# A change to a kernel

A Trainium2 kernel in raw Bass. Each change is traced through the code before it is run; then its result is given, and at the end why.

## The inputs

From the reference program:

~~~python
D_MODEL = 1024
BATCH = 1
SEQ = 256
DEPTH = 2
GLA_HEADS = 4
GLA_DK = 64
GLA_DV = 128
GLA_RANK = 16
GLA_TAU = 16.0
GLA_CHUNK = 64
DIFF_HEADS = 4
DIFF_DH = 64
DIFF_DV = 2 * DIFF_DH
Q_BLOCK = 128
A_QK = GLA_HEADS * GLA_DK
A_V = GLA_HEADS * GLA_DV
B_QK = DIFF_HEADS * 2 * DIFF_DH
B_V = DIFF_HEADS * DIFF_DV
EVEN_IN = 2 * A_QK + 2 * A_V + GLA_RANK + 2 * B_QK + B_V
EVEN_MIX = A_V + B_V
DIL_PATTERNS = ((128, 1), (512, 4), (2048, 16))
DIL_GROUPS = 3
DIL_HEADS = 4
DIL_DH = 128
ODD_IN = DIL_GROUPS * 3 * DIL_HEADS * DIL_DH
ODD_MIX = DIL_HEADS * DIL_DH
D_FF = 2816
CONV_W = 3
EPS = 1e-6
N_EVEN = (DEPTH + 1) // 2
N_ODD = DEPTH // 2
HEAD_DIM = 64
D_MIX = D_MODEL
DN_HEADS = 6
DN_WIDTH = DN_HEADS * HEAD_DIM
FX_HEADS = 6
FX_WIDTH = FX_HEADS * HEAD_DIM
POOL_GROUPS = 4
POOL_WIDTH = D_MIX - DN_WIDTH - FX_WIDTH
POOL_GROUP_DIM = POOL_WIDTH // POOL_GROUPS
POOL_WINDOWS = (2, 4, 8, 16)
CONV_WIDTH = 4
DN_CHUNK = 64
FX_BLOCK = 128
N_EXPERTS = 8
TOP_K = 2
def setup_inputs(seed=0):
    out = dict(first_inputs(seed))
    for name, value in second_inputs(seed + 1).items():
        if name != "x":
            out[name + "_2"] = value
    return out
def setup_inputs(seed=0):
    import zlib
    import numpy as np
    out = dict(_drawn_inputs(seed))
    spreads = {}
    factors = {'ev_gla_gain': 4.326,
     'ev_dq_gain': 3.449,
     'ev_dk_gain': 3.798,
     'ev_lq1': 3.946,
     'ev_lk1': 8.0,
     'ev_diff_gain': 3.469,
     'od_q_gain': 8.0,
     'od_k_gain': 8.0,
     'ffn_conv_b': 4.644,
     'dn_onorm_2': 4.983,
     'fx_qnorm_2': 7.998,
     'fx_knorm_2': 8.0,
     'ev_lk2': 3.254,
     'pool_scale_2': 4.501,
     'norm2_2': 3.708}
    for name, (base, spread) in spreads.items():
        noise = np.random.default_rng([zlib.crc32(name.encode()), seed]).standard_normal(out[name].shape)
        drawn = base * np.exp(spread * noise) if base else spread * noise
        out[name] = __import__('jax').numpy.asarray(drawn.astype(out[name].dtype))
    for name, factor in factors.items():
        out[name] = (out[name] * factor).astype(out[name].dtype)
    return out
~~~

## The kernel

This version passes the check below. Parts that the changes do not touch are left out, as marked.

~~~python
import numpy as np
P = 128
S = 256
NT = S // P
D = 1024
KC = D // P
TW = 256
RING = 6
RAW = 3
SPLIT = 3
HALF = 1024
EPS = 1e-6
NEG = -1e30
D_FF, D_FFE, N_EXP = 2816, 1536, 8
G_FFN = D_FF // TW
G_EXP = D_FFE // TW
# ... lines 17 to 31 left out
SIZES = [("ev_in", EV_IN), ("ev_out", EV_OUT), ("ffn0", 3 * G_FFN), ("od_in", OD_IN), ("od_out", OD_OUT),
         ("ffn1", 3 * G_FFN), ("m0_in", M2_IN), ("m0_out", M2_OUT), ("ffn2", 3 * G_FFN), ("m1_in", M2_IN),
# ... lines 34 to 62 left out
def constants():
# ... lines 64 to 89 left out
    for b in (1, 2, 4, 8, 16, 32):
        lo, hi = (pc, fc) if b == 1 else (fc, pc)
        off.append((hi // (2 * b) == lo // (2 * b)) & (hi % (2 * b) >= b) & (lo % (2 * b) < b))
# ... lines 93 to 98 left out
        for tt in range(2):
            src = tt * P + np.arange(P)[:, None]
            dst = np.arange(256)[None, :]
            pool[:, tt, g] = ((dst - src >= 0) & (dst - src < w)) / np.minimum(dst + 1, w) - (src == dst)
    put("pool", pool)
    put("before", np.broadcast_to((np.arange(8)[None, :] < np.arange(8)[:, None]).reshape(1, 64), (P, 64)))
    put("earlier", p < f)
    put("iota", np.broadcast_to(f, (P, P)))
    return c
def build(nc, w_dram, x_dram, prm_dram, cst_dram, out_dram, stop=None):
    import concourse.bass as bass
    from concourse import mybir
    F32 = mybir.dt.float32
    F32R = mybir.dt.float32r
    ALU = mybir.AluOpType
    ACT = mybir.ActivationFunctionType
    AX = mybir.AxisListType
    ADD, SUB, MUL, MAX, MIN = ALU.add, ALU.subtract, ALU.mult, ALU.max, ALU.min
    X = nc.alloc_sbuf_tensor("X", [P, NT, D], F32)
    HN = nc.alloc_sbuf_tensor("HN", [P, NT, D], F32)
    HT = nc.alloc_sbuf_tensor("HT", [P, KC, S], F32)
    ht_at = nc.sbuf_base - 4 * KC * S
    HTL = nc.alloc_sbuf_tensor("HTL", [P, KC, S], F32R)
    htl_at = nc.sbuf_base - 4 * KC * S
    W = nc.alloc_sbuf_tensor("W", [P, RING, KC * TW], F32)
    mw_at = nc.sbuf_base - 4 * (RING - RAW) * KC * TW
    PR = nc.alloc_sbuf_tensor("PR", [P, N_PRM], F32)
    CS = nc.alloc_sbuf_tensor("CS", [P, N_CST], F32)
    cs_at = nc.sbuf_base - 4 * N_CST
    MX = nc.alloc_sbuf_tensor("MX", [P, N_MX], F32)
    mx_at = nc.sbuf_base - 4 * N_MX
    ST_ = nc.alloc_sbuf_tensor("STAT", [P, 640], F32)
    ARENA_N = 21632
    ROWS = {m: nc.dram_tensor(f"rows_{m}", (3, 6, S), F32, kind="Internal").ap() for m in ("m0", "m1")}
    ROWC = {m: nc.dram_tensor(f"rowc_{m}", (4, 6, CH), F32, kind="Internal").ap() for m in ("m0", "m1")}
    AR = nc.alloc_sbuf_tensor("ARENA", [P, ARENA_N], F32)
    arena_at = nc.sbuf_base - 4 * ARENA_N
    HTH = nc.alloc_sbuf_tensor_at("HTH", [P, KC, S], F32R, offset=ht_at)
    MWH = nc.alloc_sbuf_tensor_at("MWH", [P, SPLIT, HALF], F32R, offset=mw_at)
    MWL = nc.alloc_sbuf_tensor_at("MWL", [P, SPLIT, HALF], F32R, offset=mw_at + 4 * SPLIT * HALF)
    assert 2 * SPLIT * HALF <= (RING - RAW) * KC * TW
    ff_n = 4 * 2 * 512
    gh_n, wh_n = 2 * 512, SPLIT * KC * TW
    assert ff_n + 2 * gh_n + 2 * wh_n <= ARENA_N
    GHH = nc.alloc_sbuf_tensor_at("GHH", [P, 2, 2, S], F32R, offset=arena_at + 4 * ff_n)
# ... lines 144 to 149 stand in the diff
    SELR = nc.alloc_sbuf_tensor_at("SELR", [P, NT, N_EXP, P], F32R, offset=arena_at)
    moe_hi_at = [dead_at, ht_at, arena_at]
    moe_lo_at = [dead_at + 4 * TILE_N, htl_at, arena_at + 4 * TILE_N]
    EWH = [nc.alloc_sbuf_tensor_at(f"EWH{k}", [P, TILE_N], F32R, offset=o) for k, o in enumerate(moe_hi_at)]
    EWL = [nc.alloc_sbuf_tensor_at(f"EWL{k}", [P, TILE_N], F32R, offset=o) for k, o in enumerate(moe_lo_at)]
    moe_at = arena_at + 4 * 2 * TILE_N
    GRH = nc.alloc_sbuf_tensor_at("GRH", [P, 2, 256], F32R, offset=moe_at)
    GRL = nc.alloc_sbuf_tensor_at("GRL", [P, 2, 256], F32R, offset=moe_at + 4 * gr_n)
    XH = nc.alloc_sbuf_tensor_at("XH", [P, 2, KC, P], F32R, offset=moe_at + 4 * 2 * gr_n)
    XL = nc.alloc_sbuf_tensor_at("XL", [P, 2, KC, P], F32R, offset=moe_at + 4 * (2 * gr_n + xs_n))
    HNH = nc.alloc_sbuf_tensor_at("HNH", [P, NT, D], F32R, offset=moe_lo_at[2])
    HNL = [nc.alloc_sbuf_tensor_at(f"HNL{t}", [P, D], F32R, offset=moe_at + 4 * (2 * gr_n + t * xs_n + KC * P)) for t in range(NT)]
    assert sel_n == TILE_N and NT * D == TILE_N
    GS = nc.alloc_sbuf_tensor_at("GS", [P, S], F32R, offset=moe_at + 4 * (2 * gr_n + 2 * xs_n))
    moe_n = 2 * TILE_N + 2 * gr_n + 2 * xs_n + S
    sel_at = -(-mx_at // 32) * 32
    YH = nc.alloc_sbuf_tensor_at("YH", [P, D], F32R, offset=sel_at)
    YL = [nc.alloc_sbuf_tensor_at(f"YL{k}", [P, D // 2], F32R, offset=o) for k, o in enumerate((sel_at + 4 * D, dead_at + 8 * TILE_N))]
    assert sel_at + 6 * D <= mx_at + 4 * N_MX and dead_at + 8 * TILE_N + 2 * D <= cs_at + 4 * CST["before"][0]
    PS = [nc.alloc_psum_tensor(f"PS{b}", [P, 512], F32) for b in range(8)]
    def prm(name):
        o, w = PRM[name]
        return PR[:, o:o + w]
    def cst(name):
        o, w = CST[name]
        return CS[:, o:o + w]
    class Carve:
        def __init__(self):
            self.at = 0
        def __call__(self, n):
            self.at += n
            assert self.at <= ARENA_N, self.at
            return AR[:, self.at - n:self.at]
    class Stats:
        at = 0
        @classmethod
        def get(cls, n):
            cls.at += n
            assert cls.at <= 640, cls.at
            return ST_[:, cls.at - n:cls.at]
    Stats.at = 0
    ident, ones, blk64 = cst("ident"), cst("ones")[:, 0:P], cst("blk64")
    eps, one, half1 = cst("eps"), cst("one"), cst("half")
    sems = {}
    def sem(name):
        if name not in sems:
            sems[name] = nc.alloc_semaphore(name)
        return sems[name]
# ... lines 198 to 221 left out
    def await_full(eng, key):
        eng.wait_ge(uses[key][2], uses[key][3])
    def release(ins, key):
        ins.then_inc(free[uses[key][0]], 1)
    def await_free_of(eng, key):
        eng.wait_ge(free[uses[key][0]], uses[key][1] + 1)
# ... lines 228 to 251 left out
    def plan_out_t(name, chunks, rot):
        for j in range((chunks + 1) // 2):
            rot((name, "oT", j))
    def plan_even():
# ... lines 256 to 259 left out
        for key in [("ev", "la"), ("ev", "kwT"), ("ev", "att", 0), ("ev", "att", 1), ("ev", "ss", 0), ("ev", "ss", 1), *scores(0), *scores(1),
                    ("ev", "kv", 0), ("ev", "kv", 1), ("ev", "kv", 2), ("evd", "t", 0, 0), ("ev", "ss", 2), ("ev", "o", 0),
                    ("evd", "t", 1, 0), ("ev", "o", 1), ("ev", "ss", 3), *scores(2), *scores(3), ("ev", "oT", 0), ("ev", "oT", 1),
                    ("evd", "o", 0), ("evd", "o", 1), ("evd", "t", 2, 0), ("evd", "t", 3, 0)]:
            rot(key)
        plan(("ev", "oT", 2), 7)
        plan(("ev", "oT", 3), 4)
        plan_y("ev", BASE["ev_out"] + EV_OUT - 1)
    def plan_odd():
        t0 = BASE["od_in"]
        rot = Rot([0, 1, 2, 3, 4, 5, 6, 7])
        for g in range(3):
            for j in range(4):
                rot(("od", "qk", g, j), t0 + 6 * g + j)
# ... lines 274 to 298 left out
    def plan_m2(m):
# ... lines 300 to 336 left out
        pair("qk")
# ... lines 338 to 359 left out
        for j in range(4):
            rot((m, "oT", j))
# ... lines 362 to 389 left out
    order = [("norm", 0), ("even",), ("norm", 1), ("ffn", "ffn0", G_FFN, "conv"),
             ("norm", 2), ("odd",), ("norm", 3), ("ffn", "ffn1", G_FFN, "conv"),
# ... lines 392 to 395 left out
    for st in order:
        if st[0] == "norm":
            plan_norm(st[1])
        elif st[0] == "even":
            plan_even()
        elif st[0] == "odd":
            plan_odd()
        elif st[0] == "m2":
            plan_m2(st[1])
        elif st[0] == "router":
            plan(("router", "logits"), 4)
            for b in range(4):
                plan(("y", moe_name[0], b), b)
            plan(("router", "place"), 7)
        elif st[0] == "moe":
            for p in range(PASSES):
                plan_moe(p)
        else:
            plan_ffn(st[1], st[2])
    n_tiles = N_TILES
    last_stage = order[-1]
    if stop is not None and last_stage[0] != "moe":
        n_tiles = {"even": BASE["ffn0"], "odd": BASE["ffn1"]}.get(last_stage[0])
        if n_tiles is None:
            names = [n for n, _ in SIZES]
            if last_stage[0] == "m2":
                n_tiles = BASE[last_stage[1] + "_out"] + M2_OUT
            elif last_stage[0] == "ffn":
                k = names.index(last_stage[1])
                n_tiles = BASE[names[k]] + SIZES[k][1]
    def v3(ap, a):
        return ap.rearrange("p (a b) -> p a b", a=a)
    class NS:
        pass
    ev = NS()
    a = Carve()
    ev.arT = a(256)
    ev.T1, ev.MN, ev.B, ev.EB, ev.ENB, ev.EW, ev.QD, ev.KD, ev.KW = [a(512) for _ in range(9)]
    ev.KWT = v3(a(512), 2)
    ev.V = v3(a(1024), 2)
    ev.GG = v3(a(1024), 2)
    ev.ATT = v3(a(1024), 8)
    ev.ST = a(3 * 512).rearrange("p (n c r v) -> p n c r v", n=3, c=2, r=2)
    ev.SQ = v3(a(1024), 2)
    ev.RS = v3(a(1024), 2)
    ev.QK = a(2048).rearrange("p (j c t) -> p j c t", j=4, c=2)
    ev.BV = v3(a(1024), 2)
    ev.SM = a(2 * 384).rearrange("p (u g k) -> p u g k", u=2, g=1)
    ev.EX = a(4 * 384).rearrange("p (u g k) -> p u g k", u=4, g=1)
    ev.OSQ = v3(a(1024), 2)
    ev.WC = a(2 * 384).rearrange("p (u g k) -> p u g k", u=2, g=1)
    ev.PT = a(2 * 384).rearrange("p (u g k) -> p u g k", u=2, g=1)
# ... lines 448 to 459 stand in the diff
    Yf = a(9 * 256)
    m2.Y = v3(Yf, 9)
    QKNf = a(6 * 256)
    m2.QKN = v3(QKNf, 6)
    m2.QD = v3(a(768), 3)
    KBf = a(768)
    m2.KB = v3(KBf, 3)
    m2.EGB = v3(a(768), 3)
    m2.KBG = v3(a(768), 2)
    m2.KDEC = v3(a(768), 2)
    m2.VB = v3(a(768), 2)
    m2.FQK = v3(a(1536), 6)
    m2.FV = v3(a(768), 2)
    m2.ZG = v3(a(768), 2)
    m2.DEC = quad(a(768))
    m2.ATQ = m2.DEC
    m2.AT = quad(a(768))
    m2.OF = quad(a(768))
    m2.M1 = quad(a(768))
    m2.UI, m2.DI = quad(MX[:, 0:768]), quad(MX[:, 768:1536])
    m2.MB = a(2304).rearrange("p (h k) -> p h k", h=6)
    m2.S = a(768).rearrange("p (b c v) -> p b c v", b=2, c=3)
    m2.SQ = v3(a(1024), 2)
    m2.RS = v3(a(1024), 2)
    m2.XP = v3(a(512), 2)
    m2.PX = v3(a(512), 2)
    m2.OSQ = v3(Yf[:, 1536:2304], 2)
    m2.ROW = HN[0:8, 0, :].rearrange("p (r t) -> p r t", t=256)
    m2.ROW2 = HN[0:8, 1, :].rearrange("p (r t) -> p r t", t=256)
    m2.WT = Yf[:, 0:768].rearrange("p (c t) -> p c t", c=3)
    m2.UU = Yf[:, 768:1536].rearrange("p (t n) -> p t n", t=2)
    m2.SM = QKNf[:, 0:768].rearrange("p (u k) -> p u k", u=2)
    m2.PT = QKNf[:, 768:1536].rearrange("p (u k) -> p u k", u=2)
    m2.EX = KBf.rearrange("p (u k) -> p u k", u=2)
    ff = NS()
    a = Carve()
    ff.GH = a(2 * 512).rearrange("p (b c t) -> p b c t", b=2, c=2)
    ff.SG = a(2 * 512).rearrange("p (b c t) -> p b c t", b=2, c=2)
    ff.YG = a(2 * 512).rearrange("p (b c t) -> p b c t", b=2, c=2)
    ff.YV = a(2 * 512).rearrange("p (b c t) -> p b c t", b=2, c=2)
    mo = NS()
    a = Carve()
    a(moe_n)
    mo.GH = a(2 * 256).rearrange("p (b n) -> p b n", b=2)
# ... lines 504 to 538 left out
    for st in order:
        if st[0] == "norm":
            resid_of[st[1]] = prev
        elif st[0] != "router":
            prev = y_names.get(st[0], st[1] if len(st) > 1 else st[0])
    last_resid = prev
    ffn_of_norm = {1: "ffn0", 3: "ffn1", 5: "ffn2"}
    mixer_of_norm = {0: "ev", 2: "od", 4: "m0", 6: "m1"}
    norm_after = {"ev": 1, "ffn0": 2, "od": 3, "ffn1": 4, "m0": 5, "ffn2": 6, "m1": 7}
    prev_mixer = {"ffn0": "ev", "ffn1": "od", "ffn2": "m0"}
# ... lines 549 to 566 left out
    half_used = sem("half_used")
# ... lines 568 to 574 left out
    hi_done, lo_done = sem("hi_done"), sem("lo_done")
# ... lines 576 to 656 left out
    def _(pool):
# ... lines 658 to 691 left out
        for st in order:
            if st == ("norm", 0):
                late_constants()
            elif st[0] == "m2":
                mixer2(st[1])
    @block.tensor
    def _(pe):
# ... lines 699 to 730 left out
        def in_channel_half(name, j, key, hf, units=2):
# ... lines 732 to 736 left out
            for c in range(units):
                for k in range(KC // 2):
                    if j == 0 and c == 0:
                        await_chunk(n, 4 * hf + k)
                    o = k * TW + c * P
# ... lines 742 to 744 left out
        def in_token_half(name, j, key, hf):
# ... lines 746 to 749 left out
            for tt in range(NT):
                for k in range(KC // 2):
                    ins = products(bank(key)[:, tt * 256:(tt + 1) * 256], False, name, h, slice(k * TW, (k + 1) * TW), 4 * hf + k,
# ... lines 753 to 800 left out
        def transposed(name, j, chunks):
            key = (name, "oT", j)
# ... lines 803 to 830 left out
        def even():
# ... lines 832 to 869 left out
            def gla_state(n):
# ... lines 871 to 875 left out
                for c in range(2):
                    ins = mm(bank(key)[:, c * 256:(c + 1) * 256], ev.KWT[half[n % 2], n // 2, c * P:(c + 1) * P],
                             ev.V[half[n % 2], n // 2, c * 256:(c + 1) * 256], start=True, stop=True)
                done(ins, key)
            def gla_out(t):
# ... lines 881 to 884 left out
                for h in range(4):
                    mm(bank(key)[:, h * P:(h + 1) * P], ev.ATT[:, 4 * (h % 2) + 2 * t + h // 2, :], ev.V[:, t, h * P:(h + 1) * P],
# ... lines 887 to 949 left out
            for j in range(2):
                await_free_of(pe, ("ev", "oT", j))
# ... lines 952 to 962 left out
            for j in range(2, 4):
                await_free_of(pe, ("ev", "oT", j))
# ... lines 965 to 967 left out
        def odd():
# ... lines 969 to 971 left out
            def scores(h):
                for g in range(3):
                    await_free_of(pe, ("od", "qk", g, h // 2))
                    await_free_of(pe, ("od", "qk", g, 2 + h // 2))
# ... lines 976 to 988 left out
            def values(h):
                key = ("od", "o", h)
                claim(pe, key)
                for g in range(3):
                    await_free_of(pe, ("od", "v", g, h // 2))
                    await_free_of(pe, ("od", "t", h, g))
                    for kt in range(NT):
                        ins = mm(bank(key)[:, kt * P:256], od.V[:, g, kt, h * P:(h + 1) * P], od.PT[:, h % 2, g, kt * 256:256 + kt * P],
# ... lines 997 to 1016 left out
            for g in range(3):
                for j in range(4):
                    in_channel("od", 6 * g + j, ("od", "qk", g, j))
# ... lines 1020 to 1045 left out
        def mixer2(m, l):
# ... lines 1047 to 1231 left out
            def qk():
                pe.wait_ge(sem(m + "_nu"), 4)
                within_chunks("qk", m2.QKN[:, 3:6])
# ... lines 1235 to 1237 left out
            between = {3: [(sums_of, 0)], 4: [(sums_of, 1)], 5: [(kk,)], 6: [(step_m, 1), (keys_turned,)],
                       7: [(step_m, 2)], 8: [(step_m, 3), (sums_of, 2)], 9: [(step_m, 4), (sums_of, 4), (values_turned,)],
                       10: [(step_m, 5), (sums_of, 5), (sums_of, 6)], 11: [(qk,), (corrected_values,), (scores_0,)]}
# ... lines 1241 to 1259 left out
            for r in range(2):
                await_free_of(pe, (m, "qk", r))
# ... lines 1262 to 1288 left out
            for j in range(2):
                await_free_of(pe, (m, "oT", j))
# ... lines 1291 to 1293 left out
            for j in range(2, 4):
                await_free_of(pe, (m, "oT", j))
# ... lines 1296 to 1443 left out
        def ffn(name, groups, kind):
# ... lines 1445 to 1448 left out
            def up(gs, i, first=False):
                for half in range(2):
# ... lines 1451 to 1456 left out
                    for c in range(2):
                        for kk in range(KC):
                            if first and half == 0 and c == 0:
                                await_chunk({"ffn0": 1, "ffn1": 3, "ffn2": 5}[name], kk)
                            o = kk * TW + c * P
# ... lines 1462 to 1501 left out
        for st in order:
            if st[0] == "norm":
                norm(st[1])
            elif st[0] == "even":
                even()
            elif st[0] == "odd":
                odd()
            elif st[0] == "m2":
                mixer2(*st[1:])
            elif st[0] == "router":
                router()
            elif st[0] == "moe":
# ... lines 1514 to 1519 left out
    def _(act):
# ... lines 1521 to 1532 left out
        def norm(n):
# ... lines 1534 to 1545 left out
                    ins = A(HN[:, t, cols], X[:, t, cols], ACT.Square, scale=D ** -0.5, accum_out=part)
                    if h == 0:
                        link(ins)
                        mark(A(part, part, ACT.Identity, bias=eps))
                link(ins)
                rs = st_rs[:, t:t + 1]
                link(A(rs, part, ACT.Ln, bias=st_ss[:, 2 * t:2 * t + 1]))
                A(rs, rs, ACT.Exp, scale=-0.5).then_inc(sem("rstd"), 1)
            g = prm("norm")
            if n == 0:
                feed(n)(0)
            if n == 7:
                normed_hi(0)
            if n < 7:
                for c in range(KC):
                    b, k = norm_place(c)
                    if k == 0:
                        await_full(act, ("norm", n, b))
                    else:
                        act.wait_ge(sem("ht_lo"), 4 * n + b + 1)
                    if n == 0 and c == 4:
                        feed(n)(1)
                    A(HTH[:, c, :], bank(("norm", n, b))[:, k * 256:(k + 1) * 256], ACT.Copy,
                      scale=g[:, n * KC + c:n * KC + c + 1]).then_inc(sem("ht_hi"), 1)
                if n == 0:
                    feed(n)(SPLIT - 1)
                if n in ffn_of_norm:
                    act.preload_act_table(ACT.Silu)
                    for k in range(EARLY, SPLIT):
                        hi(ffn_of_norm[n], k, 0)
                return
            for b in range(2):
                key = ("norm", n, b)
                await_full(act, key)
                for k, c in enumerate(NORM_CHUNKS[b]):
                    ins = A(HT[:, c, :], bank(key)[:, k * 256:(k + 1) * 256], ACT.Copy, scale=g[:, n * KC + c:n * KC + c + 1])
                release(ins, key)
            normed_hi(1)
        def normed_hi(t):
            act.wait_ge(sem("hn"), 2 * (7 * NT + t) + 2)
            A(HNH[:, t, :], HN[:, t, :], ACT.Copy).then_inc(sem("hn_hi"), 1)
        def hi(name, j, i):
            t = BASE[name] + j
            await_raw(act, t, 2 * i)
# ... lines 1590 to 1596 stand in the diff
            for k in range(EARLY if n in ffn_of_norm else 0):
                hi(ffn_of_norm[n], k, 0)
        def hi_half(name, h):
            t0 = BASE[name + "_in"]
            await_raw(act, t0 + h // 2)
            if h >= SPLIT:
                u = h - SPLIT
                if u % 2:
                    act.wait_ge(w_used, t0 + u // 2 + 1)
                else:
                    act.wait_ge(half_used, firsts_before[name] + u // 2 + 1)
            A(MWH[:, h % SPLIT, :], half_ap(name, h), ACT.Copy).then_inc(hi_done, 1)
        feeders = {n: Feeder(name, hi_half) for n, name in mixer_of_norm.items()}
        feed = feeders.get
        def squares(src, sq, name):
            A(sq, src, ACT.Square).then_inc(sem(name), 1)
        def rsqrt(key, rs, name, scale, o=0, w=512):
            await_full(act, key)
            release(A(rs[:, o:o + w], bank(key)[:, o:o + w], ACT.Ln, scale=scale, bias=eps), key)
            await_free_of(act, key)
            A(rs[:, o:o + w], rs[:, o:o + w], ACT.Exp, scale=-0.5).then_inc(sem(name), 1)
        def attn_step(i, name, heads, groups, combine, SM, EX, PT, parts="et"):
            if i < heads and "e" in parts:
                for c in range(combine):
                    u = i * combine + c
                    act.wait_ge(sem(name + "_mx"), u + 1)
                    if i >= 2 and c == 0:
                        if combine == 1:
                            for g in range(groups):
                                await_full(act, (name, "t", i - 2, g))
                        else:
                            act.wait_ge(sem(name + "_w"), i - 1)
                    b = u % (2 * combine)
                    for n, sl in enumerate((slice(0, P), slice(P, 384))):
                        j = 2 * u + n
                        ins = A(EX[:, b, :, sl], SM[:, u % 2, :, sl], ACT.Exp, bias=st_mx[:, j:j + 1],
                                accum_out=st_sum[:, j:j + 1])
                    ins.then_inc(sem(name + "_e"), 1)
            if i >= 1 and "t" in parts:
                for g in range(groups):
                    key = (name, "t", i - 1, g)
                    await_full(act, key)
                    release(A(PT[:, (i - 1) % 2, g, :], bank(key)[:, 0:384], ACT.Copy), key)
        def attn(*args):
# ... lines 1641 to 1654 left out
        def out_T(name, j):
            key = (name, "oT", j)
            await_full(act, key)
            out_hi(A(HTH[:, 2 * j:2 * j + 2, :].rearrange("p a b -> p (a b)"), bank(key)[:, :], ACT.Copy))
        def m2_out_T(m, j):
            key = (m, "oT", j)
# ... lines 1661 to 1666 left out
        def even():
# ... lines 1668 to 1745 left out
            copy_half(ev.V, ("ev", "av0"), 0)
# ... lines 1747 to 1749 left out
            copy_half(ev.V, ("ev", "av1"), 1)
# ... lines 1751 to 1782 left out
            ffn_ahead("ev")
        def odd():
            fd = feed(2)
            fd(3)
            k = 0
            def value(g, j):
                await_full(act, ("od", "v", g, j))
                copy_half(od.V[:, g], ("od", "v", g, j), j)
            def exps(h):
                attn_step(h, "od", 4, 3, 1, od.SM, od.EX, od.PT, "e")
            def turned(h):
                attn_step(h + 1, "od", 4, 3, 1, od.SM, od.EX, od.PT, "t")
            def out_hi_of(h):
                await_full(act, ("od", "o", h))
                out_hi(A(HTH[:, h, :], bank(("od", "o", h))[:, 0:256], ACT.Copy))
            for g in range(3):
                for j in range(4):
                    key = ("od", "qk", g, j)
                    await_full(act, key)
                    fd(2 * (6 * g + j) + 4)
                    if k >= 2:
                        await_full(act, ("od", "ss", (k - 2) // 4, (k - 2) % 4))
                    squares(bank(key)[:, :], od.SQ[:, k % 2, :], "od_sq")
                    if j:
                        od_scale(k - 1)
                    fd(2 * (6 * g + j) + 5)
                    k += 1
                if g == 2:
                    break
                for j in range(2):
                    await_full(act, ("od", "v", g, j))
                    fd(2 * (6 * g + 4 + j) + 4)
                    value(g, j)
                    if j == 0:
                        od_scale(k - 1)
                    fd(2 * (6 * g + 4 + j) + 5)
            exps(0)
            value(2, 0)
            od_scale(11)
            fd(37)
            exps(1)
            turned(0)
            value(2, 1)
            out_hi_of(0)
            fd(38)
            turned(1)
# ... lines 1829 to 1840 stand in the diff
            rsqrt(("od", "ss", k // 4, k % 4), od.RS[:, k % 2, :], "od_rs", 1.0 / 128)
        def mixer2(m, l):
            fd = feed(4 + 2 * l)
            fd(3)
            key = (m, "in", 7)
            ra = sem(m + "_ra")
            await_full(act, key)
            fd(4)
            abf = bank(key)[:, 256:512]
            RA, RX, RC, RF = [m2.ROW2[0:6, r, :] for r in range(4)]
            BT = m2.ROW[0:6, 2, :]
            A(RX, abf[0:6, :], ACT.Copy)
            link(A(RA, abf[0:6, :], ACT.Abs, bias=prm(f"dtb{l}")[0:6, :]))
            link(A(RA, RA, ACT.Exp, scale=-1.0))
            A(RA, RA, ACT.Ln, bias=one[0:6, :]).then_inc(ra, 1)
            A(BT, abf[32:38, :], ACT.Copy).then_inc(ra, 1)
            link(A(RC, abf[64:70, :], ACT.Copy))
            link(A(RF, RC, ACT.Abs, bias=prm(f"fb{l}")[0:6, :]))
            link(A(RF, RF, ACT.Exp, scale=-1.0))
            A(RF, RF, ACT.Ln, bias=one[0:6, :]).then_inc(ra, 1)
            taps = v3(prm(f"dnconv{l}"), 9)
            def square_of(k):
                j = M2_SUM_ORDER[k]
                if k >= 2:
                    await_full(act, (m, "ss", M2_SUM_ORDER[k - 2]))
                hv = M2_SUM_HALVES[j]
                o, w = 256 * hv[0], 256 * len(hv)
                src = m2.Y[:, 2 * j:2 * j + 2, :].rearrange("p a b -> p (a b)") if j < 3 else bank((m, "in", j))[:, :]
                squares(src[:, o:o + w], m2.SQ[:, k % 2, o:o + w], m + "_sq")
            def scale_of(k):
                j = M2_SUM_ORDER[k]
                if k >= 2:
                    act.wait_ge(sem(m + "_nu"), k - 1)
                hv = M2_SUM_HALVES[j]
                rsqrt((m, "ss", j), m2.RS[:, k % 2, :], m + "_rs", 1.0 if j < 3 else 1.0 / 64, 256 * hv[0], 256 * len(hv))
            def beta():
                act.preload_act_table(ACT.Silu)
                act.wait_ge(ra, 3)
                link(A(BT, BT, ACT.Tanh, scale=0.5))
                A(BT, BT, ACT.Identity, scale=0.5, bias=half1[0:6, :]).then_inc(ra, 1)
            def taps_of(j):
                for u in [u for u in (2 * j, 2 * j + 1) if u < 9]:
                    ins = A(m2.Y[:, u, :], bank((m, "in", j))[:, (u % 2) * 256:(u % 2) * 256 + 256], ACT.Copy, scale=taps[:, u, 3:4])
                ins.then_inc(sem(m + "_c0"), 1)
            def silus_of(j):
# ... lines 1886 to 2020 left out
            ffn_ahead(m)
# ... lines 2022 to 2027 left out
        def moe(p):
# ... lines 2029 to 2035 left out
            def hi(tile, i):
                await_raw(act, w0 + tile, 3 * BODY // RING * i)
                if tile >= SPLIT:
                    act.wait_ge(w_used, w0 + tile - SPLIT + 1 + 3 * BODY * i)
                elif tile == 0:
                    act.wait_ge(w_used, w0)
                elif tile == 1:
                    await_full(act, ("router", "logits"))
                else:
                    await_full(act, ("moe", p, "gsl"))
                A(EWH[tile % SPLIT][:, :], tile_ap(w0 + tile), ACT.Copy).then_inc(sem("moe_hi"), 1)
            def stage(e, i):
                A(XH[:, e % 2, :, :], of_expert(mo.XG, e, i), ACT.Copy).then_inc(sem("moe_xh"), 1)
            hi(0, 0)
# ... lines 2050 to 2052 left out
            hi(1, 0)
# ... lines 2054 to 2077 left out
            def group(gs, i):
                hb, b = gs % 2, 6 + gs % 2
                if gs < MOE_GROUPS - 1:
                    hi(moe_tile(gs + 1, "up0"), i)
                else:
                    hi(moe_tile(gs, "down"), i)
                act.wait_ge(w_used, w0 + moe_tile(gs, "up1") + 1 + 3 * BODY * i)
                A(mo.SG[:, hb, :], PS[b][:, 0:256], ACT.Silu).then_inc(sem("moe_silu"), 1)
                if gs < MOE_GROUPS - 1:
                    hi(moe_tile(gs + 1, "up1"), i)
                if gs and gs % G_EXP == 0:
                    expert_out(gs // G_EXP - 1, i)
                if gs < MOE_GROUPS - 1:
                    hi(moe_tile(gs, "down"), i)
# ... lines 2092 to 2106 left out
        def ffn(name, groups, kind):
# ... lines 2108 to 2111 left out
            def split(j, i):
                if j < 3 * groups:
                    hi(name, j, i)
# ... lines 2115 to 2156 left out
        for st in order:
            if st[0] == "norm":
                norm(st[1])
            elif st[0] == "even":
                even()
            elif st[0] == "odd":
                odd()
            elif st[0] == "m2":
                mixer2(*st[1:])
            elif st[0] == "router":
                pass
            elif st[0] == "moe":
# ... lines 2169 to 2174 left out
    def _(dve):
# ... lines 2176 to 2200 left out
        def norm(n):
# ... lines 2202 to 2208 left out
                normed_lo(0, 0)
            if n == 0:
                dve.wait_ge(s_const, 32)
                feed(n)(0)
            if n < 7:
                for c in range(KC):
                    b, k = norm_place(c)
                    if n == 0 and c == 4:
                        feed(n)(1)
                    dve.wait_ge(sem("ht_hi"), 8 * n + c + 1)
                    ins = STT(HTL[:, c, :], bank(("norm", n, b))[:, k * 256:(k + 1) * 256], g[:, n * KC + c:n * KC + c + 1],
                              HTH[:, c, :].bitcast(F32), MUL, SUB)
                    if k == 0:
                        ins.then_inc(sem("ht_lo"), 1)
                    else:
                        release(ins, ("norm", n, b))
                if n in mixer_of_norm:
                    feed(n)(SPLIT - 1)
                if n in ffn_of_norm:
                    for k in range(1, SPLIT):
                        lo(ffn_of_norm[n], k, 0)
                return
            for b in range(2, 4):
                key = ("norm", n, b)
                await_full(dve, key)
                for k, c in enumerate(NORM_CHUNKS[b]):
                    ins = TS(HT[:, c, :], bank(key)[:, k * 256:(k + 1) * 256], g[:, n * KC + c:n * KC + c + 1], None, MUL)
                release(ins, key)
            normed_lo(0, 1)
        def normed_lo(p, t):
            dve.wait_ge(sem("hn_hi"), NT * p + t + 1)
            TT(HNL[t][:, :], HN[:, t, :], HNH[:, t, :].bitcast(F32), SUB).then_inc(sem("hn_lo"), 1)
        def lo(name, j, i):
            t = BASE[name] + j
            dve.wait_ge(hi_done, 2 * (t + 1) + 4 * RAW * i)
            TT(WL[:, j % SPLIT, :], tile_ap(t), WH[:, j % SPLIT, :].bitcast(F32), SUB).then_inc(lo_done, 2)
        def lo_half(name, h):
            dve.wait_ge(hi_done, 2 * BASE[name + "_in"] + h + 1)
            TT(MWL[:, h % SPLIT, :], half_ap(name, h), MWH[:, h % SPLIT, :].bitcast(F32), SUB).then_inc(lo_done, 1)
        feeders = {n: Feeder(name, lo_half) for n, name in mixer_of_norm.items()}
        feed = feeders.get
        out_parts = [0]
        def await_out_hi():
            out_parts[0] += 1
# ... lines 2253 to 2259 stand in the diff
            for b in range(4):
                key = ("y", name, b)
                await_full(dve, key)
                xs = X[:, b // 2, (b % 2) * 512:(b % 2 + 1) * 512]
                release(TT(xs, xs, PS[b][:, :], ADD), key)
        def attn_step(i, name, heads, groups, combine, SM, EX, WC, masks, row=None):
            if i < heads:
                for c in range(combine):
                    u = i * combine + c
                    if u >= 2:
                        dve.wait_ge(sem(name + "_e"), u - 1)
                    for g in range(groups):
                        key = (name, "s", u, g)
                        await_full(dve, key)
                        if row is None:
                            ins = TT(SM[:, u % 2, g, :], bank(key)[:, 0:384], masks(g), ADD)
                        else:
                            for n, sl in enumerate((slice(0, P), slice(P, 384))):
                                ins = STT(SM[:, u % 2, g, sl], bank(key)[:, sl], row(n, u), masks(g)[:, sl], ADD, ADD)
                        release(ins, key)
                    for g in range(groups):
                        await_free_of(dve, (name, "s", u, g))
                    for n, sl in enumerate((slice(0, P), slice(P, 384))):
                        j = 2 * u + n
                        ins = dve.tensor_reduce(st_mx[:, j:j + 1], SM[:, u % 2, :, sl], AX.XY, MAX, negate=True)
                    ins.then_inc(sem(name + "_mx"), 1)
            if combine > 1 and i >= 1:
                h = i - 1
                dve.wait_ge(sem(name + "_e"), 2 * h + 2)
                if h >= 2:
                    await_full(dve, (name, "t", h - 2, 0))
                link(dve.reciprocal(st_ri[:, 4 * h:4 * h + 4], st_sum[:, 4 * h:4 * h + 4]))
                link(TS(st_rl, st_ri[:, 4 * h + 2:4 * h + 4], st_nlam, None, MUL))
                e = 2 * (h % 2)
                sls = (slice(0, P), slice(P, 384))
                for n, sl in enumerate(sls):
                    ins = TS(EX[:, e + 1, 0, sl], EX[:, e + 1, 0, sl], st_rl[:, n:n + 1], None, MUL)
                link(ins)
                for n, sl in enumerate(sls):
                    ins = STT(WC[:, h % 2, 0, sl], EX[:, e, 0, sl], st_ri[:, 4 * h + n:4 * h + n + 1], EX[:, e + 1, 0, sl], MUL, ADD)
                ins.then_inc(sem(name + "_w"), 1)
        def attn(*args):
            for i in range(args[1] + (args[3] > 1)):
                attn_step(i, *args)
# ... lines 2304 to 2317 left out
        def out_T(name, j):
            out_lo((name, "oT", j), 2 * j, 2)
# ... lines 2320 to 2452 left out
            fd(33)
            resid("ev")
        def odd():
            fd = feed(2)
            fd(5)
            dm = cst("dmask").rearrange("p (g k) -> p g k", g=3)
            def scaled(k):
                g, j = divmod(k, 4)
                key = ("od", "qk", g, j)
                dve.wait_ge(sem("od_rs"), k + 1)
                gain = st_gain[:, 1:2] if j < 2 else prm("odk")
                release(STT(od.QK[:, g, j].rearrange("p c t -> p (c t)"), bank(key)[:, :], gain, od.RS[:, k % 2, :], MUL, MUL), key)
            def softmax(h):
                attn_step(h, "od", 4, 3, 1, od.SM, od.EX, None, lambda g: dm[:, g, :])
            def divided(h):
                dve.wait_ge(sem("od_e"), h + 1)
                link(dve.reciprocal(st_ri[:, 2 * h:2 * h + 2], st_sum[:, 2 * h:2 * h + 2]))
                for n, sl in enumerate((slice(0, P), slice(P, 384))):
                    ex = od.EX[:, h % 2, :, sl]
                    TS(ex, ex, st_ri[:, 2 * h + n:2 * h + n + 1], None, MUL).then_inc(sem("od_w"), 1)
            def out_lo_of(h):
                out_lo(("od", "o", h), h, 1)
            for k in range(11):
                g, j = divmod(k, 4)
                J = 6 * g + j + 1
                fd(2 * J + 4)
                scaled(k)
                if k == 10:
                    break
                fd(2 * J + 5)
                if j == 3:
                    fd(2 * J + 7)
            dve.wait_ge(s_late, 16 * LATE)
            softmax(0)
            fd(35)
            divided(0)
            softmax(1)
            scaled(11)
            fd(37)
            divided(1)
            softmax(2)
            out_lo_of(0)
            softmax(3)
            fd(38)
            divided(2)
# ... lines 2498 to 2503 stand in the diff
        def mixer2(m, l):
            ra = sem(m + "_ra")
            G_, GL_, BT_ = [m2.ROW[0:6, r, :] for r in range(3)]
            R0, R1, R2, R3 = [m2.ROW2[0:6, r, :] for r in range(4)]
            fd = feed(4 + 2 * l)
            fd(4)
            dve.wait_ge(ra, 1)
            link(TS(R1, R1, prm(f"dtb{l}")[0:6, :], 0.0, ADD, MAX))
            link(TT(R1, R1, R0, ADD))
            link(TS(R1, R1, st_nea[0:6, l:l + 1], None, MUL))
            link(dve.tensor_tensor_scan(G_, cst("reset")[0:6, 0:256], R1, 0.0, MUL, ADD))
            g3 = G_.rearrange("p (n c) -> p n c", c=CH)
            TT(GL_.rearrange("p (n c) -> p n c", c=CH), g3[:, :, CH - 1:CH].broadcast_to([6, NCH, CH]), g3, SUB).then_inc(
                sem(m + "_rows"), 1)
            dve.wait_ge(ra, 3)
            link(TS(R1, R2, prm(f"fb{l}")[0:6, :], 0.0, ADD, MIN))
            link(TT(R1, R1, R3, SUB))
            link(dve.tensor_tensor_scan(R2, cst("ones")[0:6, :], R1, 0.0, MUL, ADD))
            TS(R3, R2, -1.0, None, MUL).then_inc(sem(m + "_frow"), 1)
            taps = v3(prm(f"dnconv{l}"), 9)
            def normed(k):
                j = M2_SUM_ORDER[k]
                dve.wait_ge(sem(m + "_rs"), k + 1)
                key = (m, "in", j)
                for c in M2_SUM_HALVES[j]:
                    u = 2 * j + c
                    rs = m2.RS[:, k % 2, c * 256:(c + 1) * 256]
                    if j < 3:
                        ins = STT(m2.QKN[:, u, :], m2.Y[:, u, :], 1.0 if u < 3 else 0.125, rs, MUL, MUL)
                    else:
                        gain = st_gain[:, 2 + l:3 + l] if u < 12 else prm(f"fxk{l}")
                        ins = STT(m2.FQK[:, u - 9, :], bank(key)[:, c * 256:(c + 1) * 256], gain, rs, MUL, MUL)
                n = mark(ins)
                after(n)
                dve.sem_inc(sem(m + "_nu"), 1)
                if j >= 3:
                    dve.sem_inc(free[uses[key][0]], 1)
            h3 = lambda ap: ap.rearrange("p (h v) -> p h v", h=6)
            offd, identc = v3(cst("offd"), 6), cst("identc")
            def decayed():
                dve.wait_ge(sem(m + "_dec"), 1)
                for r in range(2):
                    key = (m, "kk", r)
                    await_full(dve, key)
                    release(TT(of_half(m2.AT, r), bank_half(key), of_half(m2.DEC, r), MUL), key)
# ... lines 2549 to 2698 left out
            for r in range(2):
                key = (m, "qk", r)
# ... lines 2701 to 2734 left out
            for j in range(2):
                out_lo((m, "oT", j), M2_OT[j][0], len(M2_OT[j]))
            fd(28)
            for j in range(2, 4):
                out_lo((m, "oT", j), M2_OT[j][0], len(M2_OT[j]))
# ... lines 2740 to 2777 left out
        def select(hf):
            e = slice(4 * hf, 4 * hf + 4)
            at = mo.POS.rearrange("p (t e) -> p t e", t=NT)[:, :, e]
            slots = cst("iota").unsqueeze(1).unsqueeze(1).broadcast_to([P, NT, 4, P])
            TT(SELR[:, :, e, :], slots, bc(at, 3, P), ALU.is_equal).then_inc(sem("moe_sel"), 1)
        def moe(p):
# ... lines 2784 to 2792 left out
            def lo(tile, i):
                dve.wait_ge(sem("moe_hi"), p * MOE_TILES + tile + 1 + 3 * BODY * i)
                TT(EWL[tile % SPLIT][:, :], tile_ap(w0 + tile), EWH[tile % SPLIT][:, :].bitcast(F32), SUB).then_inc(sem("moe_lo"), 1)
# ... lines 2796 to 2801 left out
            for hf in range(2):
                for c in range(1, KC, 2):
# ... lines 2804 to 2807 left out
                    if hf == 0 and c == 1:
                        lo(0, 0)
                    if hf and c == 1:
                        stage(0, 0)
                    if hf and c == 3:
                        lo(1, 0)
# ... lines 2814 to 2822 left out
            def group(gs, i):
                hb, b = gs % 2, 6 + gs % 2
                if gs < MOE_GROUPS - 1:
                    lo(moe_tile(gs + 1, "up0"), i)
                else:
                    lo(moe_tile(gs, "down"), i)
                dve.wait_ge(sem("moe_silu"), MOE_GROUPS * p + gs + 1 + BODY * i)
                TT(mo.GH[:, hb, :], mo.SG[:, hb, :], PS[b][:, 256:512], MUL).then_inc(sem("moe_gate"), 1)
                if gs < MOE_GROUPS - 1:
                    lo(moe_tile(gs + 1, "up1"), i)
                if gs and gs % G_EXP == 0:
                    expert_out(gs // G_EXP - 1, i)
                if gs < MOE_GROUPS - 1:
                    lo(moe_tile(gs, "down"), i)
# ... lines 2837 to 2853 left out
        def ffn(name, groups, kind):
# ... lines 2855 to 2858 left out
            def split(j, i):
                if j < 3 * groups:
                    lo(name, j, i)
# ... lines 2862 to 2906 left out
        for st in order:
            if st[0] == "norm":
                norm(st[1])
            elif st[0] == "even":
                even()
            elif st[0] == "odd":
                odd()
            elif st[0] == "m2":
                mixer2(*st[1:])
            elif st[0] == "router":
                router()
            elif st[0] == "moe":
# ... lines 2919 to 2965 left out
def pack_weights(v):
    w = np.zeros((N_TILES, P, KC * TW), np.float32)
    def put_in(t, mat, cols, at=0):
        a = mat[:, cols]
        w[t].reshape(P, KC, TW)[:, :, at:at + a.shape[1]] = a.reshape(KC, P, a.shape[1]).transpose(1, 0, 2)
# ... lines 2971 to 2973 left out
    def span(o, n=TW):
# ... lines 2975 to 2981 left out
    for j in range(OD_IN):
        put_in(BASE["od_in"] + j, v["od_w_in"][0], span(j * TW))
    for j in range(OD_OUT):
        put_out(BASE["od_out"] + j, v["od_w_out"][0], (2 * j, 2 * j + 1))
    for l in range(2):
# ... lines 2987 to 2989 left out
        at = {jj: b + J for J, jj in enumerate(M2_SEQ)}
        put_in(at[7], m, units[14])
        for k, o in enumerate((1536, 1542, 2700)):
            put_in(at[7], m, span(o, 6), P + 32 * k)
        for j in range(7):
            put_in(at[j], m, units[2 * j])
            put_in(at[j], m, units[2 * j + 1], P)
        put_in(at[8], m, span(1152))
        put_in(at[9], m, span(1408, P))
        put_in(at[9], m, span(2316, P), P)
        put_in(at[10], m, span(2444))
        put_in(at[11], m, span(2706))
# ... lines 3002 to 3010 left out
    for l in range(2):
        u, d = v["ffn_w_up"][l], v["ffn_w_down"][l]
        ffn(BASE[f"ffn{l}"], G_FFN, lambda g: (u, span(g * TW)), lambda g: (u, span(D_FF + g * TW)), lambda g: (d, g))
    ffn(BASE["ffn2"], G_FFN, lambda g: (v["ffn_gate_2"][0], span(g * TW)), lambda g: (v["ffn_up_2"][0], span(g * TW)),
        lambda g: (v["ffn_down_2"][0], g))
    groups = G_EXP * N_EXP
    for g in range(groups):
        e, cols = g // G_EXP, span(g % G_EXP * TW)
        t = BASE["moe"] + (0 if g == 0 else 3 * g - 1)
        for half in range(2):
            both = w[t + half].reshape(P, KC // 2, 2, TW)
            rows = slice(half * D // 2, (half + 1) * D // 2)
            for k, mat in enumerate((v["moe_gate_2"], v["moe_up_2"])):
                both[:, :, k] = mat[0, e, rows, cols].reshape(KC // 2, P, TW).transpose(1, 0, 2)
# ... lines 3025 to 3040 left out
~~~

## The check

Each version is built for the chip and then run in the instruction-level simulator with its race detector on. The run must end, and the outputs must be finite and agree with the reference within bounds. A version can fail by a data race, a semaphore race, a deadlock, NaN or inf, wrong values, a read of memory that it has not written, or a refusal by the build. The simulator fills memory that was never written with NaN and refuses most reads of bytes that still belong to an earlier tile.

## Change 1, to the kernel above

~~~diff
--- before.py
+++ after.py
@@ -144,6 +144,7 @@
     GHL = nc.alloc_sbuf_tensor_at("GHL", [P, 2, 2, S], F32R, offset=arena_at + 4 * (ff_n + gh_n))
     WH = nc.alloc_sbuf_tensor_at("WH", [P, SPLIT, KC * TW], F32R, offset=arena_at + 4 * (ff_n + 2 * gh_n))
     WL = nc.alloc_sbuf_tensor_at("WL", [P, SPLIT, KC * TW], F32R, offset=arena_at + 4 * (ff_n + 2 * gh_n + wh_n))
+    WL1_AT = ff_n + 2 * gh_n + wh_n + KC * TW
     TILE_N, sel_n, gr_n, xs_n = KC * TW, NT * N_EXP * P, 2 * 256, 2 * KC * P
     dead_at = -(-(cs_at + 4 * CST["reset"][0]) // 32) * 32
     assert dead_at + 8 * TILE_N <= cs_at + 4 * (CST["pool"][0] + CST["pool"][1])
@@ -448,12 +449,14 @@
     od = NS()
     a = Carve()
     od.QK = a(24 * 256).rearrange("p (g j c t) -> p g j c t", g=3, j=4, c=2)
-    od.V = a(3 * 1024).rearrange("p (g t n) -> p g t n", g=3, t=2)
     od.SQ = v3(a(1024), 2)
     od.RS = v3(a(1024), 2)
     od.SM = a(2 * 1152).rearrange("p (u g k) -> p u g k", u=2, g=3)
     od.EX = a(2 * 1152).rearrange("p (u g k) -> p u g k", u=2, g=3)
+    a(WL1_AT - a.at)
     od.PT = a(2 * 1152).rearrange("p (u g k) -> p u g k", u=2, g=3)
+    a(WL1_AT + 2 * KC * TW - a.at)
+    od.V = a(3 * 1024).rearrange("p (g t n) -> p g t n", g=3, t=2)
     m2 = NS()
     a = Carve()
     quad = lambda f: f.rearrange("p (t h i) -> p t h i", t=2, h=6)
@@ -1590,7 +1593,14 @@
             if j >= SPLIT:
                 act.wait_ge(w_used, t - SPLIT + 1 + 2 * RAW * i)
             else:
-                await_full(act, (prev_mixer[name], "oT", 3) if prev_mixer[name] != "od" else ("od", "o", 3))
+                if prev_mixer[name] != "od":
+                    await_full(act, (prev_mixer[name], "oT", 3))
+                elif j == 0:
+                    await_free_of(act, ("od", "qk", 2, 3))
+                elif j == 1:
+                    act.wait_ge(sem("od_e"), 4)
+                else:
+                    await_full(act, ("od", "o", 3))
             A(WH[:, j % SPLIT, :], tile_ap(t), ACT.Copy).then_inc(hi_done, 2)
         def ffn_ahead(mixer):
             n = norm_after[mixer]
@@ -1829,12 +1839,13 @@
             exps(2)
             exps(3)
             out_hi_of(1)
+            fd(39)
+            hi("ffn1", 0, 0)
             turned(2)
-            fd(39)
             turned(3)
             for h in (2, 3):
                 out_hi_of(h)
-            ffn_ahead("od")
+            hi("ffn1", 1, 0)
         def od_scale(k):
             if k >= 2:
                 await_free_of(act, ("od", "qk", (k - 2) // 4, (k - 2) % 4))
@@ -2253,7 +2264,7 @@
             dve.wait_ge(sem("out_hi"), out_parts[0])
         def resid(name):
             n = norm_after.get(name)
-            if n in ffn_of_norm:
+            if n in ffn_of_norm and name != "od":
                 lo(ffn_of_norm[n], 0, 0)
             elif n in mixer_of_norm:
                 feed(n)(1)
@@ -2498,6 +2509,8 @@
             divided(3)
             out_lo_of(1)
             fd(39)
+            await_full(dve, ("od", "t", 3, 2))
+            lo("ffn1", 0, 0)
             for h in (2, 3):
                 out_lo_of(h)
             resid("od")
~~~

### Trace

1. The hunks in order.
 - `WL1_AT` names an arena offset.
 - The `od` carve moves SQ, RS, SM and EX down, puts PT at `WL1_AT` and V last.
 - `hi` for ffn1 gets waits by tile: 0 on the free of `("od","qk",2,3)`, 1 on `od_e` >= 4, otherwise `("od","o",3)`.
 - ACT `odd` runs `fd(39)` and `hi("ffn1",0,0)` before `turned(2)`, and `hi("ffn1",1,0)` replaces `ffn_ahead("od")`.
 - DVE `resid` skips its `lo` for "od".
 - DVE `odd` waits for `("od","t",3,2)` and runs `lo("ffn1",0,0)` before `out_lo_of(2)`.

2. Arena addresses, in floats. `ff_n`=4096, `gh_n`=1024, `wh_n`=6144.
 - WH spans 6144..12288: slot 0 is 6144..8192, slot 1 8192..10240, slot 2 10240..12288.
 - WL spans 12288..18432: slot 0 is 12288..14336, slot 1 starts at 14336 = `WL1_AT`.
 - New od: QK 0..6144, SQ ..7168, RS ..8192, SM ..10496, EX ..12800, gap of 1536, PT 14336..16640, gap of 1792, V 18432..21504.
 - The end, 21504, is under 21632, so the Carve assert holds. Both gap sizes are positive.

3. Could the moved buffers meet ffn0's leftovers? SQ and RS sit on WH slot 0, and PT on WL slots 1 and 2. V lies past every ffn buffer. The first SQ write follows `await_full(act, key)` of a qk product, which depends on norm 2 and so on ffn0's result. V halves are likewise written after their own products. All of V is still written by `copy_half(od.V[:, g], ..., j)`, and views keep their shapes, so no reader finds unwritten bytes.

4. Does `hi("ffn1",0,0)` overwrite live SQ or RS? SQ's last use is the ss product for k=11. ACT's `od_scale(11)` awaits that product's full in `rsqrt`. RS[1] is last read by `scaled(11)`, whose STT carries the release of `("od","qk",2,3)`. RS[0] is read by `scaled(10)` earlier on DVE, and the Trainium skill on PSUM states that VectorE's queue is strict FIFO. The new `await_free_of` therefore covers the whole of slot 0. This wait is exact rather than loose.

5. `hi("ffn1",1,0)` writes 8192..10240, which is SM[0] and most of SM[1]. Its readers are the DVE reduce, finished before `od_mx`, and ACT exps. `ins.then_inc(sem(name + "_e"), 1)` fires once per head with combine=1, so the count 4 means exps(3) has finished. The last DVE write there, softmax(3), preceded that. EX begins at 10496, outside the slot. No conflict.

6. Does `lo("ffn1",0,0)` hit EX? It writes 12288..14336, and EX[1] is 11648..12800, so 512 floats of head 3's exponentials overlap. Their readers are the PE turns of head 3, groups 1 and 2. The Trainium skill on TensorE says matmuls complete in program order; with groups issued in order, `("od","t",3,2)` full covers all three. DVE's own `divided(3)` comes before the turns of head 3, which need it, and exps(3) preceded it through `od_e`. PT starts at 14336, exactly past the slot. The overlap is closed by `await_full(dve, ("od", "t", 3, 2))`.

7. PT reuse: turned(2) writes PT[0] after ACT's `out_hi_of(0)` awaited o 0; turned(3) writes PT[1] after `out_hi_of(1)`. Both remain ahead of them in the new order. Tiles 1 and 2 of lo, and tile 2 of hi, come in norm 3, beyond the last attention read. Tile 2 keeps the old `("od","o",3)` wait.

8. Counter order. The od tiles are 18 in and 2 out, 40 halves, 0..39. With N = BASE ffn1, half 39 brings `hi_done` to 2N. The moved hi brings 2N+2, which is what `lo` awaits: 2*(t+1). Because `fd(39)` stays directly before `hi`, no half is counted after a whole tile. On DVE `fd(39)` also stays before `lo`, keeping `lo_done` monotone. `resid("od")` has n=3, which is in neither remaining branch, so the lo is not repeated.

9. Does replacing `ffn_ahead("od")` preserve the count of tiles? It ran `range(EARLY ...)`, while norm runs `range(EARLY, SPLIT)`. The explicit calls supply tiles 0 and 1, which matches EARLY=2. The definition of EARLY is left out, so that match is not proven by a printed line. A value of 1 would convert tile 1 twice; the three-way wait agrees with 2.

10. Could DVE's new wait deadlock? The turns of head 3 need `divided(3)`, already issued. In the old ACT order `turned(3)` already precedes `out_hi_of(2)`, and `out_lo_of(2)` follows that hi part, so head 3's turns never needed `out_lo_of(2)`. The new wait adds no cycle. The awaited hi tile 0 needs only `scaled(11)`, ahead on DVE, plus its raw tile. With three raw slots, that tile follows tile N-3, halves 34 and 35, which both engines consumed by `fd(35)`.

11. Could ACT's earlier `fd(39)` deadlock? For h=39, u=36 is even, so it waits `half_used >= firsts_before + 19`: PE must have used half 36, head 0's output product. That needs out_hi and out_lo of head 0, both already ahead, and lo of half 36, done by DVE's `fd(37)`. A cycle would arise if PE placed that product after `values(2)`, which needs turned(2). The PE order is in left-out lines. The old order already required the product before turned(3), and head 0's values are ready far earlier. No printed line shows a cycle.

12. The new calls use the same ACT copy and DVE subtract on SBUF with F32R outputs as before, so operand rules do not change. `a.at` is an attribute of Carve and resolves.

13. Weighing: no certain fault was found. The riskiest access is the early lo into EX's tail, closed by the head 3 turn wait. The residual risks are the unseen PE placement of head 0's product and EARLY. The forecast is a pass.

Verdict before the run: it passes the check (chance of passing: 77 in 100).

### Result

The version passed the check. It also gave the right result on a Trainium2 chip.

## Why change 1 passed

A near version failed with a data race:

~~~text
RaceCondition: Single-core race (core 0)
READ(MWH_50) without proper synchronization with prior op WRITE(MWH_50) which is Activation instruction #367, but this READ is only synchronized with Activation instructions through #363.
Prior Instruction I-11396 : ACT Activation wait:S[half_used]>=36 out=[dt.float32r@MWH_50_set:[[3072, 128], [1, 1024]]] in=[dt.float32@W_set+1024:[[12288, 128], [1, 1024]], 0, 1, 0] func=ActivationFunctionType.Copy  update:S[hi_done]++1
[cut]
~~~

From that version to this one:

~~~diff
--- before.py
+++ after.py
@@ -1840,7 +1840,7 @@
             exps(3)
             out_hi_of(1)
+            fd(39)
             hi("ffn1", 0, 0)
             turned(2)
-            fd(39)
             turned(3)
             for h in (2, 3):
~~~

The easiest place to break was the shared counter `hi_done`. `hi_half` adds 1 per half and `hi` adds 2 per whole tile, while `lo_half` waits only for the total `2 * BASE[name + "_in"] + h + 1`. The `od` halves are 0..39, so half 39 needs the total 2N, N being the base of ffn1.

Here `fd(39)` stands before `hi("ffn1", 0, 0)`, so half 39 brings 2N and tile 0 brings 2N+2, the value that `lo` awaits.

In the near version the tile's copy came first. Its +2 lifted the total from 2N-1 to 2N+1, so the wait for 2N could pass before half 39 had been copied. The message fits: the write takes `W_set+1024`, an odd half, writes MWH without an offset (39 % 3 = 0), and waits `S[half_used]>=36`. For h=39 the code adds 19 to `firsts_before`, whose value of 17 is inferred. The reader's engine is not named. It is likely the DVE subtract in `lo_half(39)`.

The deciding rule comes from the code: a wait on a count holds only if increments arrive in the order it assumes.

The new overlaps are closed too: the free of `("od", "qk", 2, 3)`, `od_e` at 4, and `await_full(dve, ("od", "t", 3, 2))` before the write over EX's last 512 floats.

The trace in hindsight. The forecast was right. Step 8 decided it: half 39 gives 2N, then the tile gives 2N+2, and "no half is counted after a whole tile" is exactly what the near version broke. Its numbers recount correctly, as do the offsets of step 2 and the 512-float overlap of step 6. The last step named the early lo over EX as riskiest; that access is closed, but the near failure came from the counter order. Step 9 inferred EARLY=2 from left-out lines, and step 11 left the PE's place for head 0's product open. The clean run settles that the earlier `fd(39)` does not deadlock and that the tile counts agree.

To carry over. When a copy that raises a shared counter is moved ahead, list all increments of that counter in issue order and check each consumer's threshold against them: the whole-tile copy here must stay behind the last half copy.
